# A change to a kernel

A Trainium2 kernel in raw Bass. Each change is traced through the code before it is run; then its result is given, and at the end why.

## The inputs

From the reference program:

~~~python
D_MODEL = 1024
BATCH = 1
SEQ = 256
DEPTH = 2
HEAD_DIM = 64
D_MIX = D_MODEL
D_FF = 2752
EPS = 1e-6
NEG_INF = -1e30
BLOCK = 128
CONV_CH = D_MODEL // 2
CONV_WIDTH = 31
SWA_Q_HEADS = (D_MIX - CONV_CH) // HEAD_DIM
SWA_KV_HEADS = 2
SWA_GROUP = SWA_Q_HEADS // SWA_KV_HEADS
SWA_WINDOW = 128
EVEN_IN = 2 * CONV_CH + (SWA_Q_HEADS + 2 * SWA_KV_HEADS) * HEAD_DIM
DIL_HEADS = 8
DIL_PAIRS = ((128, 1), (512, 4), (2048, 16))
POOL_CH = D_MIX - DIL_HEADS * HEAD_DIM
POOL_SIZES = (2, 4, 8, 16)
POOL_GROUP = POOL_CH // len(POOL_SIZES)
ODD_IN = 3 * DIL_HEADS * HEAD_DIM + POOL_CH
N_EVEN = (DEPTH + 1) // 2
N_ODD = DEPTH // 2
MLA_HEADS = 4
MLA_Q_RANK = 256
MLA_KV_RANK = 128
MLA_NOPE = 64
MLA_ROPE = 32
MLA_V = 64
ROPE_THETA = 10000.0
CONV_WIDTH_2 = 256
CONV_K = 3
DSA_HEADS = 4
DSA_HEAD_DIM = 64
IDX_HEADS = 8
IDX_DIM = 32
DSA_TOPK_MAX = 256
GLA_HEADS = 4
GLA_DK = 32
GLA_DV = 64
GLA_GATE_RANK = 16
GLA_TAU = 16.0
GLA_CHUNK = 64
N_BRANCH = 4
BRANCH_WIDTH = 256
def setup_inputs(seed=0):
    out = dict(first_inputs(seed))
    for name, value in second_inputs(seed + 1).items():
        if name != "x":
            out[name + "_2"] = value
    return out
def setup_inputs(seed=0):
    import zlib
    import numpy as np
    out = dict(_drawn_inputs(seed))
    spreads = {}
    factors = {'ev_ln_b': 3.139,
     'ev_q_norm_g': 4.541,
     'ev_k_norm_g': 4.591,
     'ev_sinks': 5.369,
     'od_q_norm_g': 4.733,
     'od_k_norm_g': 5.153,
     'mla_q_norm_g_2': 8.0,
     'mla_kv_norm_g_2': 5.663,
     'gla_b_gate_2': 3.865,
     'gla_norm_g_2': 3.167}
    for name, (base, spread) in spreads.items():
        noise = np.random.default_rng([zlib.crc32(name.encode()), seed]).standard_normal(out[name].shape)
        drawn = base * np.exp(spread * noise) if base else spread * noise
        out[name] = __import__('jax').numpy.asarray(drawn.astype(out[name].dtype))
    for name, factor in factors.items():
        out[name] = (out[name] * factor).astype(out[name].dtype)
    return out
~~~

## The kernel

This version passes the check below. Parts that the changes do not touch are left out, as marked.

~~~python
import itertools
from contextlib import ExitStack
import numpy as np
import concourse.bass as bass
from concourse import mybir
F32 = mybir.dt.float32
F32R = mybir.dt.float32r
I32 = mybir.dt.int32
ALU = mybir.AluOpType
ACT = mybir.ActivationFunctionType
AX = mybir.AxisListType.X
D = 1024
KD = 8
S = 256
# ... lines 15 to 27 left out
def _consts():
# ... lines 29 to 35 left out
    half = 16
# ... lines 37 to 53 left out
    first = np.concatenate(parts, axis=1)
# ... lines 55 to 77 left out
    def then_inc(self, sem, n):
        return self
# ... lines 80 to 95 left out
    def inc(self, name, *steps, by=1):
        n = self.n[name] = self.n.get(name, 0) + by
        for s in steps:
            assert not self.final or self.value[s] == (name, n), s
            assert self.final or s not in self.value, s
            self.value[s] = (name, n)
        return self.sem(name), by
    def dma(self, name, *steps):
        return self.inc(name, *steps, by=16)
    def at(self, *step):
        if not self.final:
            return None, 1
        name, n = self.value[step]
        return self.sem(name), n
# ... lines 110 to 119 left out
        before, self.had[b] = self.had.get(b), user
        return b, before
    def take_pair(self, one, two):
        at = {b: n for n, b in enumerate(self.free)}
        b = min((b for b in at if b % 2 == 0 and b + 1 in at), key=lambda b: max(at[b], at[b + 1]))
        before = []
# ... lines 126 to 135 left out
        self.e, self.unit, self.due = e, 0, 0
def weave(gens, after=None):
    live, r = list(gens), 0
    while live:
        r += 1
        for item in list(live):
            if r >= item[0]:
                try:
                    next(item[1])
                except StopIteration:
                    live.remove(item)
        if live and after is not None:
            after()
def build(nc, A, out):
    ctx = ExitStack()
    with ctx:
        K = Count(nc, ctx)
# ... lines 153 to 168 left out
        PS = ctx.enter_context(nc.psum_tensor("ps", [128, 8, 512], F32))
# ... lines 170 to 217 left out
        def plan_cols(w, c0, n):
            nk = 4 if n <= 256 else 2
            for k in range(0, KD, nk):
                plan.append(([(0, cols(w, k, k + nk, c0, c0 + n), (nk, stride(n)), 0)], nk * stride(n)))
        def plan_rows(w, rows):
            for r in rows:
                plan.append(([(0, w[r:r + 128, :], (1, 1024))], 1024))
        def plan_up(wg, wu, F):
            c = 0
            while F - c >= 256:
                plan_cols(wg, c, 256)
                plan_cols(wu, c, 256)
# ... lines 230 to 246 left out
        ev, od = A["ev_w_in"][0], A["od_w_in"][0]
        first = []
        def plan_ffn(i):
            first.append(len(plan))
            wg, wu, wd, F = ffns[i]
            plan_up(wg, wu, F)
# ... lines 253 to 264 stand in the diff
            for c in (512, 0):
                plan_cols(od, c, 512)
            for c in (1536, 1792):
                plan_cols(od, c, 256)
            plan_cols(od, 1024, 512)
            for r in (512, 768, 0, 256):
                plan_rows(A["od_w_out"][0], [r, r + 128])
        def plan_mixer2(l):
            first.append(len(plan))
            w2 = A["w_in_2"][l]
            for c, n, _ in X2:
                plan_cols(w2, c, n)
            for kind, n, h in FILL:
                if kind == "cv":
                    plan_cols(w2, 416 + 256 * n, 256)
                elif kind == "gate":
                    plan_cols(w2, 2648 + 1024 * n + 512 * h, 512)
# ... lines 282 to 288 left out
        class Ffn:
            def __init__(self, g, i, gl, coef, c):
# ... lines 291 to 296 left out
                self.sg = [sb(f"sg{i}_{j}", [128, 2, 2 * S], c=c) for j in range(2)]
                self.rows = [(self.fh[:, f, :], None if self.odd and f == self.nf - 1 else self.fl[:, f, :],
                              ("fl", g, f // 2)) for f in range(self.nf)]
        class Attend:
            def __init__(self, P, H, al, qT, kT, vN, mask, scale, dst, sink=None, mult=None, apart=False,
# ... lines 302 to 305 left out
                self.sm = [al([128, 2, 256]) for _ in range(3)]
                self.pt = [al([128, 512]) for _ in range(2)]
                self.mx = al([128, 4, 16])
        class Even:
            def __init__(self, c):
                def al(shape, n=itertools.count()):
                    return sb(f"ev_{next(n)}", shape, c=c)
                self.g, self.gl = 1, 1
                self.mh = sb("ev_mh", [128, 8, S], F32R, c)
                self.ml = sb("ev_ml", [128, 8, S], F32R, c)
# ... lines 316 to 321 left out
                self.qkv = sb("ev_qkv", [128, 2, 768], c=c)
# ... lines 323 to 330 left out
                self.sk = sb("ev_sk", [128, 8], c=c)
                self.skp = sb("ev_skp", [128, 8], c=c)
                qkv, qT, kT, hr = self.qkv, self.qT, self.kT, self.hr
                self.at = Attend("swa", 8, al, lambda h: qT[64 * (h % 2):64 * (h % 2) + 64, h // 2, :],
                                 lambda h: kT[64 * (h % 2):64 * (h % 2) + 64, 0, :],
                                 lambda kt, h: qkv[:, kt, 640 + (h % 2) * 64:704 + (h % 2) * 64],
                                 both_tiles("swa"), lambda t, h: hr[:, t, h:h + 1], self.o, sink=self.skp, apart=True, crossed=True)
                self.cwr = sb("ev_cwr", [35, 512], c=c)
                self.cwt = sb("ev_cwt", [128, GROUPS, 4, STEPS], c=c)
# ... lines 340 to 348 stand in the diff
                    return sb(f"od_{next(n)}", shape, c=c)
                self.g, self.gl = 4, 4
                self.mh = sb("od_mh", [128, 8, S], F32R, c)
                self.ml = sb("od_ml", [128, 8, S], F32R, c)
                self.u = sb("od_u", [128, 4, 16 + S], c=c)
# ... lines 354 to 356 left out
                self.qkv = sb("od_qkv", [128, 2, 1536], c=c)
# ... lines 358 to 364 left out
                qkv, qT, kT, hr = self.qkv, self.qT, self.kT, self.hr[0]
                self.at = Attend("dil", 8, al, lambda h: qT[64 * (h % 2):64 * (h % 2) + 64, h // 2, :],
                                 lambda h: kT[64 * (h % 2):64 * (h % 2) + 64, h // 2, :],
                                 lambda kt, h: qkv[:, kt, 1024 + h * 64:1088 + h * 64], both_tiles("dil"),
                                 lambda t, h: hr[:, t, h:h + 1], self.o, mult=both_tiles("mult"), apart=True,
                                 late=True)
                self.rows = [(self.mh[:, 4 + k, :], self.ml[:, 4 + k, :], ("od ml",)) for k in range(4)]
                self.rows += [(self.mh[:, k, :], self.ml[:, k, :], ("dil oT", k // 2)) for k in range(4)]
        class Mixer2:
            def __init__(self, l, g, c):
# ... lines 375 to 401 left out
                self.gq, self.gk, self.cum, self.e1, self.e2 = [al([128, S]) for _ in range(5)]
# ... lines 403 to 437 left out
        evs, ods = staged(Even), staged(Odd)
# ... lines 439 to 444 left out
        def tensor_program(e):
            side = Side(e)
# ... lines 447 to 483 left out
            def row(g):
                ps = room(("row", g))
                e.wait_ge(*K.at("diag", g))
                if g == 0:
                    e.wait_ge(*K.at("one"))
                e.matmul(ps[:, 0:256], one[:, :], dgr[:, 0, :], start=True, stop=False)
                w = e.matmul(ps[:, 0:256], one[:, :], dgr[:, 1, :], start=False, stop=True)
                w.then_inc(*K.inc("row", ("row", g)))
                done("row", g)
            def tiles(g, ps, n, nk, steps=()):
                for k0 in range(0, KD, nk):
                    u, *w = unit()
                    wh, wl = view(w[0], (nk, n)), view(w[1], (nk, n))
                    for kk in range(nk):
                        k = k0 + kk
                        h_ready(g, k)
                        for j, o in enumerate(ps):
                            sl = slice(j * 128, j * 128 + 128)
                            m = three(o, wh[:, kk, sl], wl[:, kk, sl], hTh[:, k, :], hTl[:, k, :], k == 0, k == KD - 1)
                    m.then_inc(*K.inc("prod", ("used", u), *(steps if k0 + nk == KD else ())))
                    yield
            def wide_tiles(g, ps, *steps):
                for half in range(2):
# ... lines 507 to 516 left out
                    m.then_inc(*K.inc("prod", ("used", u), *(steps if half else ())))
            def tiles_in_turn(g, ps, *steps):
                us = []
                for j in range(2):
                    sl = slice(j * 128, j * 128 + 128)
                    for half in range(2):
# ... lines 523 to 530 left out
                        if j:
                            m.then_inc(*K.inc("prod", ("used", u), *(steps if half else ())))
                    yield
            def x_cols(g, c, n):
                ps = {}
                nk = 4 if n <= 256 else 2
                for k0 in range(0, KD, nk):
                    u, *w = unit()
                    vh, vl = view(w[0], (nk, stride(n))), view(w[1], (nk, stride(n)))
                    for kk in range(nk):
                        k = k0 + kk
                        h_ready(g, k)
                        for t in range(2):
                            sl = slice(t * 128, t * 128 + 128)
                            if k == 0:
                                ps[t] = room(("in", g, c, t))
                            m = three(ps[t][:, 0:n], hTh[:, k, sl], hTl[:, k, sl], vh[:, kk, 0:n], vl[:, kk, 0:n],
                                      k == 0, k == KD - 1)
                            if k == KD - 1:
                                m.then_inc(*K.inc("prod", ("in mm", g, c, t), *([("used", u)] if t else [])))
                    if k0 + nk < KD:
                        m.then_inc(*K.inc("prod", ("used", u)))
                    yield
                for t in range(2):
                    done("in", g, c, t)
            def down(g, rows, ahead=0):
                ps = {}
                for t in range(2):
                    for n in range(2):
                        ps[t, n] = room(("dn", g, t, n))
                for k, (h, lo, step) in enumerate(rows[0:len(rows) - ahead]):
                    u, wh, wl = unit()
                    e.wait_ge(*K.at(*step))
                    last = k + 1 == len(rows)
                    for n in range(2):
                        cols_n = slice(n * 512, n * 512 + 512)
                        for t in range(2):
                            ts = slice(t * 128, t * 128 + 128)
                            if lo is None:
                                e.matmul(ps[t, n], h[:, ts], wh[:, cols_n], start=False, stop=False)
                                m = e.matmul(ps[t, n], h[:, ts], wl[:, cols_n], start=False, stop=last)
                            else:
                                m = three(ps[t, n], h[:, ts], lo[:, ts], wh[:, cols_n], wl[:, cols_n], k == 0, last)
                            steps = [("dn", g, t, n)] if last else []
                            if t and n:
                                steps.append(("used", u))
                            if steps:
                                m.then_inc(*K.inc("prod", *steps))
                            if last:
                                done("dn", g, t, n)
                        yield
# ... lines 582 to 653 left out
            def transposed(P, src, nk):
                for k0 in range(0, nk, 2):
                    ps = room((P + " oT", k0))
                    for t in range(2):
                        e.wait_ge(*K.at(P + " o", t))
                    for j in range(2):
                        for t in range(2):
                            c = (2 * j + t) * 128
                            w = e.transpose(ps[:, c:c + 128], src[:, t, (k0 + j) * 128:(k0 + j) * 128 + 128], ident)
                    w.then_inc(*K.inc("hT", (P + " oT mm", k0)))
                    done(P + " oT", k0)
            def attend(a):
                P, H = a.P, a.H
# ... lines 667 to 710 left out
                        if a.apart:
                            done(P + " sc 2", i)
                    yield
            def even(m):
# ... lines 715 to 735 stand in the diff
                        e.wait_ge(*K.at("ev u4", j0))
                        for n in range(2 * STEPS):
                            j, k = j0 + n // STEPS, n % STEPS
                            c = 256 * (n // STEPS)
# ... lines 740 to 742 left out
                            if n + 1 == 2 * STEPS:
                                w.then_inc(*K.inc("tap_mm", ("ev tap mm", j0)))
                            if n + 1 in (6, 11, 16):
                                yield
                        done("ev tap", j0)
                def swa():
                    yield
                    yield
                    yield
                    for t in range(2):
                        e.wait_ge(*K.at("in ev", g, 0, t))
                    heads_T("ev q", 128, 4, lambda h, t: m.qkv[:, t, h * 128:h * 128 + 128])
                    e.wait_ge(*K.at("ev k scaled"))
                    heads_T("ev k", 128, 1, lambda h, t: m.qkv[:, t, 512:640])
                    yield
                    e.wait_ge(*K.at("ev k T", 0))
                    yield from attend(m.at)
                    transposed("swa", m.o, 4)
                def layer_norm():
                    ps = room(("ev mean",))
                    e.wait_ge(*K.at("ev conv"))
                    for j in range(4):
                        w = e.matmul(ps[:, 0:256], C("ones"), m.acc[:, j, :], start=j == 0, stop=j == 3)
                    w.then_inc(*K.inc("ln_mm", ("ev mean mm",)))
                    done("ev mean")
                    yield
                    yield
                    ps = room(("ev var",))
                    e.wait_ge(*K.at("ev sq"))
                    for t in range(2):
                        for j in range(4):
                            w = e.matmul(ps[:, t:t + 1], m.sq[:, j, t * 128:t * 128 + 128], C("ones", 0, 1),
                                         start=j == 0, stop=j == 3)
                    w.then_inc(*K.inc("ln_mm", ("ev var mm",)))
                    done("ev var")
                    yield
                    yield
                    ps = room(("ev rs",))
                    e.wait_ge(*K.at("ev diag"))
                    for t in range(2):
# ... lines 783 to 789 stand in the diff
                for _ in x_cols(g, 512, 512):
                    pass
                for _ in x_cols(g, 0, 512):
                    pass
                row(g)
                def pool():
                    for j0 in (0, 2):
                        two_tiles = tiles_in_turn(g, room(("od u", j0)), ("od u mm", j0))
                        next(two_tiles)
                        yield
                        next(two_tiles)
                        done("od u", j0)
                        yield
                    yield from x_cols(g, 1024, 512)
                    e.wait_ge(*K.at("od pooled"))
                    e.wait_ge(*K.at("par", g))
# ... lines 806 to 811 left out
                    yield from down(g, m.rows)
                def dil():
                    yield
                    e.wait_ge(*K.at("od k scaled"))
                    heads_T("od k", 128, 4, lambda h, t: m.qkv[:, t, 512 + h * 128:640 + h * 128])
                    for t in range(2):
                        e.wait_ge(*K.at("in ev", g, 0, t))
                    heads_T("od q", 128, 4, lambda h, t: m.qkv[:, t, h * 128:h * 128 + 128])
# ... lines 820 to 823 left out
                    for _ in range(4):
                        next(turns)
# ... lines 826 to 830 left out
                    yield from turns
                    transposed("dil", m.o, 4)
                weave([(1, dil()), (1, pool())])
            def mixer2(m):
                g, P, N = m.g, m.P, m.N
                norm_T(g)
                for _ in x_cols(g, *X2[0][0:2]):
                    pass
                for _ in x_cols(g, *X2[1][0:2]):
                    pass
                row(g)
                def gates():
                    for c, n, at in X2[2:4]:
                        yield from x_cols(g, c, n)
                    for kind, n, h in FILL:
                        if kind == "cv":
                            yield from tiles_in_turn(g, room((P, "cv", n)), (P, "cv mm", n))
                            continue
                        if kind == "gate":
                            yield from x_cols(g, 2648 + 1024 * n + 512 * h, 512)
# ... lines 851 to 887 left out
                def dsa():
# ... lines 889 to 899 left out
                    for t in range(2):
                        nk = 128 * (t + 1)
                        for h0 in (0, 2):
# ... lines 903 to 905 left out
                            for j in range(2):
                                for x in range(2):
                                    rows = slice(32 * (h0 + x), 32 * (h0 + x) + 32)
# ... lines 909 to 920 left out
                def gla():
# ... lines 922 to 937 left out
                    e.wait_ge(*K.at("par", g))
# ... lines 939 to 962 left out
                    for lev in range(7):
# ... lines 964 to 970 left out
                        for half in range(2):
# ... lines 972 to 980 left out
                            w.then_inc(*K.inc("gla_mm", (P, "lev mm", lev, half)))
# ... lines 982 to 1002 left out
                def mla():
# ... lines 1004 to 1016 left out
                    for t in range(2):
                        sl = slice(t * 128, t * 128 + 128)
                        ps = room((P, "qn", t))
                        if t == 0:
                            e.wait_ge(*K.at("ev", (P, "cq", 1)))
                            e.wait_ge(*K.at("par", P, "mla"))
# ... lines 1023 to 1054 left out
        def scalar_program(e):
            side = Side(e)
# ... lines 1057 to 1068 left out
            def catch_up():
# ... lines 1070 to 1090 left out
            def x_cols(n):
                for k0 in range(0, KD, 4 if n <= 256 else 2):
                    side.due += 1
                    yield
            def by_token(g, c, n, dst, ts=(0, 1), src=lambda ps: ps):
                if c in (0, 512, X2[0][0]):
                    e.wait_ge(*K.at("rstd", g))
                for t in ts:
                    e.wait_ge(*K.at("in mm", g, c, t))
                    e.activation(dst(t), src(bk("in", g, c, t)[:, 0:n]), ACT.Copy, scale=st8[:, 4 + t:5 + t]).then_inc(
                        *K.inc("in_act", ("in ev", g, c, t), ("ev", ("in", g, c, t))))
            def down(rows):
                for k in range(len(rows)):
                    yield
                    side.due += 1
                    if k + 1 < len(rows):
                        yield
            def ffn(f):
# ... lines 1109 to 1156 left out
                side.due += 1
# ... lines 1158 to 1162 left out
            def heads_T(P, d, H, dst, scale=None):
                k = {} if scale is None else {"scale": scale}
                for h0 in range(0, H, 2):
                    m = min(2, H - h0)
                    e.wait_ge(*K.at(P + " hT", h0))
                    e.activation(dst[:, h0:h0 + m, :].rearrange("p h s -> p (h s)"), bk(P, h0)[0:d, 0:m * 256], ACT.Copy,
                                 **k).then_inc(*K.inc("heads", (P + " T", h0), ("ev", (P, h0))))
            def transposed(P, nk, dh):
                for k0 in range(0, nk, 2):
                    e.wait_ge(*K.at(P + " oT mm", k0))
                    e.activation(flat(dh[:, k0:k0 + 2, :]), bk(P + " oT", k0)[:, 0:512], ACT.Copy).then_inc(
                        *K.inc("oT", (P + " oT hi", k0)))
            def head_norm(P, src, sq, after):
                for step in after:
                    e.wait_ge(*K.at(*step))
                e.activation(sq, src, ACT.Square).then_inc(*K.inc("hn_sq", (P, "hn sq")))
            def attend(a):
                P, H = a.P, a.H
# ... lines 1181 to 1201 left out
                            l = a.mx[:, 3, 8 * t:8 * t + H]
                            e.wait_ge(*K.at(P + " sink in", t))
                            e.activation(l, l, ACT.Exp).then_inc(*K.inc("exp", (P + " sink", t)))
                    yield
            def even(m):
# ... lines 1207 to 1217 stand in the diff
                            yield
                        for j in range(2):
# ... lines 1220 to 1225 stand in the diff
                    for _ in range(4):
                        yield
                    e.wait_ge(*K.at("ev normed"))
                    for j in range(4):
                        e.activation(m.sq[:, j, :], m.acc[:, j, :], ACT.Silu, scale=m.cb[:, j, 1:2],
                                     bias=m.cb[:, j, 2:3]).then_inc(*K.inc("ln_silu"))
                    e.wait_ge(*K.now("ln_silu"))
                    e.activation(m.mh[:, 0:4, :], m.sq[:, :, :], ACT.Copy).then_inc(*K.inc("ln_silu", ("ev mh",)))
                def swa():
                    head_norm("ev q", m.qkv[:, :, 0:512], m.hq[:, :, 0:512], [("in ev", g, 0, t) for t in range(2)])
                    yield
                    head_norm("ev k", m.qkv[:, :, 512:640], m.hq[:, :, 512:640],
                              [("in ev", g, 512, t) for t in range(2)])
                    yield
                    yield
                    yield
                    e.wait_ge(*K.at("par", g))
                    e.activation(m.qg[:, 1:2], m.qg[:, 1:2], ACT.Copy, scale=-1.0).then_inc(*K.inc("less_k"))
                    heads_T("ev q", 128, 4, m.qT, m.qg[:, 0:1])
                    e.wait_ge(*K.now("less_k"))
                    heads_T("ev k", 128, 1, m.kT, m.qg[:, 1:2])
# ... lines 1247 to 1253 stand in the diff
                def project(q):
                    yield from x_cols(512)
                    by_token(g, 512 * q, 512, lambda t: m.qkv[:, t, q * 512:(q + 1) * 512])
                def norm(P, q):
                    sl = slice(512 * q, 512 * q + 512)
                    head_norm(P, m.qkv[:, :, sl], m.hq[:, :, sl], [("in ev", g, 512 * q, t) for t in range(2)])
                weave([(1, project(1))], catch_up)
                norm("od k", 1)
                weave([(1, project(0))], catch_up)
                def pool():
                    for j0 in (0, 2):
                        yield
                        split()
                        side.due += 1
                        yield
                    for k in range(3):
                        side.due += 1
                        yield
                    yield
                    by_token(g, 1024, 512, lambda t: m.qkv[:, t, 1024:1536])
                    side.due += 1
                def finish():
                    for k in range(4):
                        e.wait_ge(*K.at("od pool mm", k))
                        e.activation(m.mh[:, 4 + k, :], bk("od pool", k)[:, 0:256], ACT.Copy,
                                     scale=m.psc[:, k:k + 1]).then_inc(*K.inc("pool_hi", ("od mh", k)))
                    yield
                    yield from down(m.rows)
                def dil():
                    norm("od q", 0)
                    yield
                    e.wait_ge(*K.at("par", g))
# ... lines 1286 to 1293 left out
                    for _ in range(4):
                        next(turns)
# ... lines 1296 to 1298 left out
                    yield from turns
                    transposed("dil", 4, m.mh[:, 0:4, :])
                weave([(1, dil()), (1, pool()), (9, finish())], catch_up)
            def mixer2(m):
                g, P, N = m.g, m.P, m.N
                norm_T(m)
                def project(groups):
                    for c, n, at in groups:
                        yield from x_cols(n)
                        by_token(g, c, n, lambda t: m.nat[:, t, at:at + n], ts=(1,))
                def but_last(n):
                    for k0 in range(0, KD, 4 if n <= 256 else 2):
                        if k0:
                            side.due += 1
# ... lines 1313 to 1316 left out
                def gates():
# ... lines 1318 to 1321 left out
                    e.wait_ge(*K.at("half", g))
# ... lines 1323 to 1356 left out
                def short_conv():
                    for _ in range(4):
                        yield
                    e.wait_ge(*K.at(P, "conv y"))
                    e.activation(m.bh[:, 2:4, :], m.y[:, :, :], ACT.Copy).then_inc(*K.inc("conv_hi", (P, "conv hi")))
# ... lines 1362 to 1465 left out
            for rows, src, n in ((slice(0, 6), A["norm_g"].rearrange("l j n -> (l j) n"), 0),
                                 (slice(6, 8), A["attn_norm_g_2"], 1), (slice(8, 10), A["ffn_norm_g_2"], 2)):
                e.dma_start(grow[rows, :], src).then_inc(*K.dma("grow", *([("grow",)] if n == 2 else [])))
# ... lines 1469 to 1490 left out
        def vector_program(e):
            side = Side(e)
# ... lines 1493 to 1501 left out
            def catch_up():
# ... lines 1503 to 1521 left out
            def diag(g):
                e.wait_ge(*K.at("rstd", g))
                for t in range(2):
                    e.tensor_scalar(dgr[:, 0, 128 * t:128 * t + 128], ident, st8[:, 4 + t:5 + t], None,
                                    ALU.mult).then_inc(*K.inc("diag"))
                e.wait_ge(*K.now("diag"))
                for t in range(2):
                    stt(dgr[:, 1, 128 * t:128 * t + 128], ident, st8[:, 4 + t:5 + t],
                        dgr[:, 0, 128 * t:128 * t + 128].bitcast(F32), ALU.mult, ALU.subtract).then_inc(
                        *K.inc("diag", *([("diag", g)] if t else [])))
            def row(g):
                e.wait_ge(*K.at("row", g))
                e.tensor_copy(R22, bk("row", g)[:, 0:256].unsqueeze(1).broadcast_to([128, 2, 256])).then_inc(
                    *K.inc("R", ("R", g), ("ev", ("row", g))))
                e.wait_ge(*K.at("R", g))
            def x_cols(n):
                for k0 in range(0, KD, 4 if n <= 256 else 2):
                    side.due += 1
                    yield
# ... lines 1541 to 1548 left out
            def down(g, rows, coef):
                for k in range(len(rows)):
                    for n in range(2):
                        if k + 1 == len(rows):
                            for t in range(2):
                                residual(g, coef, t, n)
                        if n and k + 2 < len(rows):
                            side.due += 1
                        if n == 0 or k + 1 < len(rows):
                            yield
                side.due += 2
            def ffn(f):
# ... lines 1561 to 1599 left out
                def conv_weights(m):
                    e.wait_ge(*K.at("ev cw mm"))
                    ps = bk("ev cw")[:, 0:140].rearrange("p (j k) -> p j k", j=4)
                    e.tensor_scalar(m.cwt[:, :, :, :].rearrange("p q j k -> p j k q"),
                                    ps[:, :, 0:32].rearrange("p j (k q) -> p j k q", q=GROUPS), 0.5, None,
                                    ALU.mult).then_inc(*K.inc("ev_cw", ("ev taps",)))
# ... lines 1606 to 1707 left out
            def transposed(P, nk, dh, dl, *last):
                for k0 in range(0, nk, 2):
                    e.wait_ge(*K.at(P + " oT hi", k0))
# ... lines 1711 to 1721 left out
            def attend(a, between=lambda turn: None):
                P, H = a.P, a.H
# ... lines 1724 to 1726 left out
                for turn in range(H + 3):
# ... lines 1728 to 1740 left out
                    if 0 <= turn - 3 < H:
                        t, h0 = groups[turn - 3]
                        if h0 == H - 2:
# ... lines 1744 to 1746 left out
                            if a.crossed:
                                o = a.dst[:, t, :].rearrange("p (j i e) -> p i j e", j=2, i=4)
                                src = bk(P + " o", t)[:, 0:512].rearrange("p (i j e) -> p i j e", i=4, j=2)
                                rr = r.rearrange("p (i j) -> p i j", i=4).unsqueeze(3).broadcast_to([128, 4, 2, 64])
                            else:
                                o = a.dst[:, t, :].rearrange("p (h e) -> p h e", h=H)
                                src = bk(P + " o", t)[:, 0:H * 64].rearrange("p (h e) -> p h e", h=H)
                                rr = r.unsqueeze(2).broadcast_to([128, H, 64])
                            e.tensor_tensor(o, src, rr, ALU.mult).then_inc(
# ... lines 1756 to 1767 left out
                    if turn < H:
# ... lines 1769 to 1776 left out
                        if a.sink is not None and i == 0:
                            e.wait_ge(*K.at("ev less sinks"))
# ... lines 1779 to 1787 left out
                            e.wait_ge(*K.now("att_mx"))
                            e.tensor_tensor(mx[:, 3, c0:c0 + H], mx[:, 1, c0:c0 + H], a.sink[:, 0:H],
                                            ALU.subtract).then_inc(*K.inc("att_sum", (P + " sink in", t)))
                    yield
            def even(m):
# ... lines 1793 to 1817 stand in the diff
                            th, k = m.th[j], j0 + j
# ... lines 1819 to 1824 stand in the diff
                            yield
                            yield
                            yield
                        e.wait_ge(*K.at("ev tap mm", j0))
                        for j in (j0, j0 + 1):
                            c = 256 * (j - j0)
                            e.tensor_scalar(m.acc[:, j, :], bk("ev tap", j0)[:, c:c + 256], m.cb[:, j, 0:1], None,
                                            ALU.add).then_inc(
                                *K.inc("conv", *([("ev", ("ev tap", j0))] if j > j0 else []),
                                       *([("ev conv",)] if j == 3 else [])))
                def layer_norm():
# ... lines 1836 to 1845 left out
                    for t in range(2):
                        e.tensor_scalar(dg[:, t, :], ident, m.vr[:, 2 + t:3 + t], 512.0, ALU.mult,
                                        ALU.mult).then_inc(*K.inc("ln", *([("ev diag",)] if t else [])))
# ... lines 1849 to 1857 left out
                    e.wait_ge(*K.at("ev mh"))
                    e.tensor_tensor(m.ml[:, 0:4, :], m.sq[:, :, :], m.mh[:, 0:4, :].bitcast(F32),
                                    ALU.subtract).then_inc(*K.inc("ln", ("ev ml",)))
                def swa():
                    head_norm("ev q", m.hq[:, :, 0:512], m.hr[:, :, :], 8, 64, 64.0)
                    yield
                    head_norm("ev k", m.hq[:, :, 512:640], m.hk[:, :, :], 2, 64)
                    yield
                    e.wait_ge(*K.at("ev k", "hn"))
                    k = m.qkv[:, :, 512:640].rearrange("p t (j e) -> p t j e", j=2)
                    e.tensor_tensor(k, k, m.hk[:, :, :].unsqueeze(3).broadcast_to([128, 2, 2, 64]),
                                    ALU.mult).then_inc(*K.inc("hn", ("ev k scaled",)))
                    e.wait_ge(*K.at("ev q", "hn"))
                    yield
# ... lines 1872 to 1878 stand in the diff
                norm_T(m)
                weave([(1, x_cols(512))], catch_up)
                diag(g)
                head_norm("od k", m.hq[:, :, 512:1024], m.hr[1][:, :, :], 8, 64)
                def keys():
                    e.wait_ge(*K.at("od k", "hn"))
                    for t in range(2):
                        k = m.qkv[:, t, 512:1024].rearrange("p (h e) -> p h e", h=8)
                        per_head(k, m.hr[1][:, t, :], 8).then_inc(*K.inc("hn", *([("od k scaled",)] if t else [])))
                    yield
                weave([(1, x_cols(512)), (4, keys())], catch_up)
                row(g)
                def pool():
                    u, pl, w1 = m.u, m.pl, m.w1
                    for j0 in (0, 2):
                        yield
                        split()
                        e.wait_ge(*K.at("od u mm", j0))
                        e.tensor_tensor(u[:, j0:j0 + 2, 16:], two(bk("od u", j0)), R22, ALU.mult).then_inc(
                            *K.inc("run", ("ev", ("od u", j0))))
                        side.due += 1
                        yield
                    side.due += 1
                    e.wait_ge(*K.now("run"))
                    e.wait_ge(*K.at("od pad"))
                    src, k = u, 0
                    for step, n in ((1, 4), (2, 3), (4, 2), (8, 1)):
                        q, at = 4 - n, (0 if n == 4 else 3 - n)
                        e.tensor_tensor(pl[:, q, :], src[:, at, 16:], src[:, at, 16 - step:16 - step + S],
                                        ALU.add).then_inc(*K.inc("run"))
                        if n > 1:
                            dst = w1[k % 2]
                            e.tensor_tensor(dst[:, 4 - n:3, 16:], src[:, at + 1:, 16:],
                                            src[:, at + 1:, 16 - step:16 - step + S],
                                            ALU.add).then_inc(*K.inc("run"))
                            e.wait_ge(*K.now("run"))
                            src, k = dst, k + 1
                        if n % 2:
                            yield
                            side.due += 1
# ... lines 1919 to 1930 left out
                    for q in range(4):
                        e.wait_ge(*K.at("od mh", q))
                        stt(m.ml[:, 4 + q, :], bk("od pool", q)[:, 0:256], m.psc[:, q:q + 1],
                            m.mh[:, 4 + q, :].bitcast(F32), ALU.mult, ALU.subtract).then_inc(
                            *K.inc("pool_lo", ("ev", ("od pool", q)), *([("od ml",)] if q == 3 else [])))
                    side.due += 1
                    yield
                    yield from down(g, m.rows, 1.0)
# ... lines 1939 to 1959 left out
            def mixer2(m):
# ... lines 1961 to 1967 left out
                def by_token(c, n, at):
                    e.wait_ge(*K.at("in mm", g, c, 0))
                    e.wait_ge(*K.at("rstd", g))
                    e.tensor_scalar(m.nat[:, 0, at:at + n], bk("in", g, c, 0)[:, 0:n], st8[:, 4:5], None,
                                    ALU.mult).then_inc(*K.inc("in_dve", ("in ev", g, c, 0), ("ev", ("in", g, c, 0))))
# ... lines 1973 to 1980 left out
                e.tensor_scalar(st8[:, 6:8], st8[:, 4:6], 0.5, None, ALU.mult).then_inc(*K.inc("half", ("half", g)))
                weave([(1, project(X2[1:2]))], catch_up)
                row(g)
                def gates():
# ... lines 1985 to 2025 left out
                def short_conv():
# ... lines 2027 to 2038 left out
                    e.wait_ge(*K.at("par", g))
# ... lines 2040 to 2051 left out
                    e.tensor_tensor(m.y, m.y, R22, ALU.mult).then_inc(*K.inc("short", (P, "conv y")))
                    yield
                def conv_low():
                    e.wait_ge(*K.at(P, "conv hi"))
# ... lines 2056 to 2104 left out
                def gla():
# ... lines 2106 to 2210 left out
                    e.wait_ge(*K.at("par", g))
# ... lines 2212 to 2224 left out
                def mla():
# ... lines 2226 to 2262 left out
                    for dst, src in ((q4, v), (k4, k4s)):
                        e.tensor_tensor(dst[:, :, :, 64:80], src[0], src[1], ALU.subtract).then_inc(*K.inc("mla"))
                        e.tensor_tensor(dst[:, :, :, 80:96], src[2], src[3], ALU.add).then_inc(
# ... lines 2266 to 2275 left out
        def gpsimd_program(e):
# ... lines 2277 to 2312 left out
            e.memset(evs.cwr[0:1, :], 0.0).then_inc(*K.inc("pad", ("ev no tap",)))
            norm(0), even(evs), norm(2), norm(3), odd(ods), norm(5), mixer2(m0), norm(7), mixer2(m1), norm(9)
# ... lines 2315 to 2317 left out
        def sync_program(e):
            def whole_x(g):
                e.wait_ge(*K.at("x", g - 1, 1, 1))
            def load(name, *parts, steps):
                for n, (o, src) in enumerate(parts):
                    e.dma_start(o, src, allow_slow_non_contiguous=True).then_inc(
# ... lines 2324 to 2326 left out
            def even_load(m):
                whole_x(m.g)
                load("par_ev", *[(m.qg[r, i:i + 1], col(A[w][0], 1)) for r in (top, low)
                       for i, w in enumerate(("ev_q_norm_g", "ev_k_norm_g"))],
                     (m.sk[:, :], A["ev_sinks"].broadcast_to([128, 8])), steps=[("par", m.g)])
# ... lines 2332 to 2339 left out
            def shifted_load(m, j0):
                e.wait_ge(*K.at("ev pad"))
                e.wait_ge(*K.at("ev u", j0 + 1))
                n = S + 4 * (STEPS - 1)
                load(f"ev_shift_{j0}", (shift[j0:j0 + 2].rearrange("j p s -> p j s"), m.u[:, j0:j0 + 2, :]),
                     steps=[("ev shift", j0)])
                e.wait_ge(*K.at("ev shift", j0))
                load(f"ev_u4_{j0}", *[(m.u4[quarters[k], j0:j0 + 2, :, 0:n].rearrange("c j q s -> c (j q) s"),
                                       shift[j0:j0 + 2, :, 1 + k:1 + k + n].rearrange("j (q c) s -> c (j q) s", q=GROUPS))
                                      for k in range(GROUPS)], steps=[("ev u4", j0)])
            def odd_load(m):
                whole_x(m.g)
                load("par_od", (m.pw[:, :, :], A["od_pool_w"][0].rearrange("g c j -> c g j")),
# ... lines 2353 to 2355 left out
                     steps=[("par", m.g)])
            def mixer2_load(m):
# ... lines 2358 to 2362 left out
                load("par_" + m.P,
# ... lines 2364 to 2366 left out
                     (m.gng[:, :], A["gla_norm_g_2"][l].rearrange("(a n) -> a n", a=1).broadcast_to([128, 64])),
                     (m.qng[:, :], A["mla_q_norm_g_2"][l].rearrange("(k p) -> p k", p=128)),
                     (m.kng[:, :], col(A["mla_kv_norm_g_2"][l], 1)), steps=[("par", m.g)])
            def mla_load(m):
                load("mla_" + m.P, (m.wq, A["mla_w_q_up_2"][m.l].rearrange("(k p) n -> p k n", p=128)),
# ... lines 2372 to 2378 stand in the diff
                if u >= NS:
                    e.wait_ge(*K.at("lo", u - NS))
                parts, n = plan[u]
                for i, (off, src, shape, *at) in enumerate(parts):
                    dst = stage[u % NS][:, off:off + shape[0] * shape[1]]
                    if len(src.shape) == 3:
                        dst = dst.rearrange("p (a b) -> p a b", a=shape[0])
                    for c in at:
                        dst = dst[:, :, c:c + src.shape[2]]
                    if src.shape[0] == 64:
                        dst = dst[64 * i:64 * i + 64, :]
                    e.dma_start(dst, src).then_inc(
# ... lines 2391 to 2426 left out
def kernel(**inputs):
    import numpy as _np
    import concourse.bacc as _bacc
    from concourse import mybir as _mybir
    from concourse.bass_utils import run_bass_kernel_spmd as _run
# ... lines 2432 to 2443 left out
~~~

## The check

Each version is built for the chip and then run in the instruction-level simulator with its race detector on. The run must end, and the outputs must be finite and agree with the reference within bounds. A version can fail by a data race, a semaphore race, a deadlock, NaN or inf, wrong values, a read of memory that it has not written, or a refusal by the build. The simulator fills memory that was never written with NaN and refuses most reads of bytes that still belong to an earlier tile. The race detector takes semaphore waits and drains, with what follows from them, as order. Queue order serves between TensorE's matmuls and transposes, except in the row-tile case below; on another engine it does not order a compute instruction's write after an earlier compute instruction's read, whatever the distance. It also counts as data races, when nothing orders them, two engines on one PSUM bank and 32-partition quadrant, reads included; two matmuls from different row tiles of one tiling mode into one bank and quadrant; and two Pool instructions in which different Q7 cores both read or both write the same 16 partitions, the cores being counted from each operand's start partition. A wait on an engine's compute instruction covers its earlier compute instructions. Most reads of SBUF or PSUM bytes last written under another tensor's name are refused, padding included.

## Change 1, to the kernel above

~~~diff
--- before.py
+++ after.py
@@ -253,12 +253,12 @@
             plan_down(wd, F)
         def plan_even():
             first.append(len(plan))
-            plan_cols(ev, 1024, 512)
-            plan_cols(ev, 1536, 256)
             for c in (0, 256):
                 plan_cols(ev, c, 256)
                 plan_cols(ev, 512 + c, 256)
-            for r in (512, 768, 0, 256):
+            plan_cols(ev, 1024, 512)
+            plan_cols(ev, 1536, 256)
+            for r in (0, 256, 512, 768):
                 plan_rows(A["ev_w_out"][0], [r, r + 128])
         def plan_odd():
             first.append(len(plan))
@@ -340,9 +340,9 @@
                 self.wv = sb("ev_wv", [128, GROUPS, 4, STEPS], c=c)
                 self.w4 = sb("ev_w4", [128, GROUPS, 4, STEPS, 32], c=c)
                 self.cb = sb("ev_cb", [128, 4, 3], c=c)
-                self.rows = [(self.mh[:, 4 + k, :], self.ml[:, 4 + k, :], ("swa oT", k // 2))
-                             for k in range(4)]
-                self.rows += [(self.mh[:, k, :], self.ml[:, k, :], ("ev ml",)) for k in range(4)]
+                self.rows = [(self.mh[:, k, :], self.ml[:, k, :], ("ev ml",)) for k in range(4)]
+                self.rows += [(self.mh[:, 4 + k, :], self.ml[:, 4 + k, :], ("swa oT", k // 2))
+                              for k in range(4)]
         class Odd:
             def __init__(self, c):
                 def al(shape, n=itertools.count()):
@@ -715,21 +715,21 @@
                 g = m.g
                 norm_T(g)
                 def products():
-                    heads = x_cols(g, 0, 512)
-                    for _ in range(3):
-                        next(heads)
-                        yield
-                    next(heads)
-                    row(g)
-                    yield
-                    yield from heads
-                    yield from x_cols(g, 512, 256)
                     for j0 in (0, 2):
                         ps = [room(("ev u", j0 + j)) for j in range(2)]
                         yield from tiles(g, [b[:, 0:256] for b in ps], 256, 4)
-                        yield from tiles(g, [b[:, 256:512] for b in ps], 256, 4, [("ev u mm", j0)])
+                        gates = tiles(g, [b[:, 256:512] for b in ps], 256, 4, [("ev u mm", j0)])
+                        next(gates)
+                        yield
+                        next(gates)
+                        if not j0:
+                            row(g)
                         for j in range(2):
                             done("ev u", j0 + j)
+                        yield
+                    yield from x_cols(g, 0, 512)
+                    yield from x_cols(g, 512, 256)
+                def conv():
                     e.wait_ge(*K.at("ev w4"))
                     for j0 in (0, 2):
                         ps = room(("ev tap", j0))
@@ -783,7 +783,7 @@
                         w = e.matmul(ps[:, t * 128:t * 128 + 128], C("ones"), dg[:, t, :], start=True, stop=True)
                     w.then_inc(*K.inc("ln_mm", ("ev rs mm",)))
                     done("ev rs")
-                weave([(1, products()), (7, swa()), (23, down(g, m.rows)), (22, layer_norm())])
+                weave([(1, products()), (11, conv()), (15, swa()), (24, down(g, m.rows)), (18, layer_norm())])
             def odd(m):
                 g = m.g
                 norm_T(g)
@@ -1207,11 +1207,6 @@
                 g = m.g
                 norm_T(m)
                 def products():
-                    yield from x_cols(512)
-                    by_token(g, 0, 512, lambda t: m.qkv[:, t, 0:512].rearrange("p (i j e) -> p j i e", i=4, j=2),
-                             src=lambda ps: ps.rearrange("p (j i e) -> p j i e", j=2, i=4))
-                    yield from x_cols(256)
-                    by_token(g, 512, 256, lambda t: m.qkv[:, t, 512:768])
                     for j0 in (0, 2):
                         for _ in range(4):
                             side.due += 1
@@ -1220,6 +1215,11 @@
                             th = m.th[j][:, 256:512]
                             e.wait_ge(*K.at("ev u scaled", j0 + j))
                             e.activation(th, th, ACT.Tanh, scale=0.5).then_inc(*K.inc("ev_tanh", ("ev tanh", j0 + j)))
+                    yield from x_cols(512)
+                    by_token(g, 0, 512, lambda t: m.qkv[:, t, 0:512].rearrange("p (i j e) -> p j i e", i=4, j=2),
+                             src=lambda ps: ps.rearrange("p (j i e) -> p j i e", j=2, i=4))
+                    yield from x_cols(256)
+                    by_token(g, 512, 256, lambda t: m.qkv[:, t, 512:768])
                 def layer_norm():
                     e.wait_ge(*K.at("ev centred"))
                     e.activation(m.sq[:, :, :], m.acc[:, :, :], ACT.Square).then_inc(*K.inc("ln_sq", ("ev sq",)))
@@ -1247,7 +1247,7 @@
                     yield
                     yield from attend(m.at)
                     transposed("swa", 4, m.mh[:, 4:8, :])
-                weave([(1, products()), (6, swa()), (23, down(m.rows)), (22, layer_norm())], catch_up)
+                weave([(1, products()), (14, swa()), (24, down(m.rows)), (18, layer_norm())], catch_up)
             def odd(m):
                 g = m.g
                 norm_T(m)
@@ -1793,25 +1793,19 @@
                 g = m.g
                 norm_T(m)
                 def products():
-                    for n in range(4):
-                        side.due += 1
-                        if n == 1:
-                            diag(g)
-                        if n == 3:
-                            row(g)
-                        yield
-                    e.wait_ge(*K.at("par", g))
-                    e.tensor_scalar(m.skp[:, :].rearrange("p (i j) -> p i j", i=4),
-                                    m.sk[:, :].rearrange("p (j i) -> p i j", j=2), -1.0, None,
-                                    ALU.mult).then_inc(*K.inc("ev_cw", ("ev less sinks",)))
-                    yield from x_cols(256)
                     for j0 in (0, 2):
                         for half in range(4):
                             side.due += 1
+                            if half == 1 and not j0:
+                                diag(g)
+                            if half == 3 and not j0:
+                                row(g)
                             yield
                         e.wait_ge(*K.at("ev u mm", j0))
                         for j in range(2):
                             th, k = m.th[j], j0 + j
+                            if j0:
+                                e.wait_ge(*K.at("ev u", k - 2))
                             e.tensor_tensor(two(th[:, :]), two(bk("ev u", k)), R22, ALU.mult).then_inc(
                                 *K.inc("ev_u", ("ev u scaled", k), ("ev", ("ev u", k))))
                         for j in range(2):
@@ -1819,6 +1813,12 @@
                             e.wait_ge(*K.at("ev tanh", k))
                             stt(m.u[:, k, PAD:], th[:, 256:512], 1.0, th[:, 0:256], ALU.add, ALU.mult).then_inc(
                                 *K.inc("ev_u", ("ev u", k)))
+                    e.wait_ge(*K.at("par", g))
+                    e.tensor_scalar(m.skp[:, :].rearrange("p (i j) -> p i j", i=4),
+                                    m.sk[:, :].rearrange("p (j i) -> p i j", j=2), -1.0, None,
+                                    ALU.mult).then_inc(*K.inc("ev_cw", ("ev less sinks",)))
+                    yield from x_cols(512)
+                    yield from x_cols(256)
                 def conv():
                     for j0 in (0, 2):
                         if j0:
@@ -1872,7 +1872,7 @@
                     yield
                     yield from attend(m.at)
                     transposed("swa", 4, m.mh[:, 4:8, :], m.ml[:, 4:8, :])
-                weave([(1, products()), (7, swa()), (18, conv()), (23, down(g, m.rows, 1.0)), (22, layer_norm())],
+                weave([(1, products()), (15, swa()), (14, conv()), (24, down(g, m.rows, 1.0)), (18, layer_norm())],
                       catch_up)
             def odd(m):
                 g = m.g
@@ -2372,7 +2372,7 @@
                      (m.wkv, A["mla_w_kv_up_2"][m.l]), steps=[("par", m.P, "mla")])
             before = {first[1] + 10: (even_load, evs), first[0] + 30: (filter_load, evs),
                       **{first[0] + 44 + k: (taps_load, evs, k) for k in range(GROUPS)},
-                      first[1] + 20: (shifted_load, evs, 0), first[2] + 2: (shifted_load, evs, 2), first[4] + 10: (odd_load, ods),
+                      first[1] + 14: (shifted_load, evs, 0), first[1] + 18: (shifted_load, evs, 2), first[4] + 10: (odd_load, ods),
                       first[6] + 10: (mixer2_load, m0), first[6] + 34: (mla_load, m0),
                       first[8] + 10: (mixer2_load, m1), first[8] + 34: (mla_load, m1)}
             def unit(u):
~~~

### Trace

1. The hunks in order.
- `plan_even`: the weight units become conv columns (8 units), `1024,512` (4), `1536,256` (2), then `w_out` rows 0, 256, 512, 768.
- `Even.rows`: the `("ev ml",)` rows come first, the `("swa oT", k // 2)` rows last.
- TensorE `products`: the `ev u` tiles come first, `row(g)` follows the fourth unit, and the taps move into a new generator `conv`. Starts: conv 11, swa 15, down 24, layer_norm 18.
- ScalarE `products`: the Tanh part precedes both `by_token` calls. Starts: swa 14, down 24, layer_norm 18.
- VectorE `products`: `diag` and `row` move into the `j0` loop, a wait on `("ev u", k - 2)` is added, and the `skp` write moves later. Starts: swa 15, conv 14, down 24, layer_norm 18.
- Sync `before`: `shifted_load` moves to units `first[1] + 14` and `first[1] + 18`.

2. Do the plan and the consumers agree? `plan_cols` with n = 256 has `nk = 4`, so two units; n = 512 has `nk = 2`, so four. Relative to `first[1]`: units 0-1 are columns 0:256, 2-3 are 512:768, 4-5 are 256:512, 6-7 are 768:1024, 8-11 the queries, 12-13 keys and values. `plan_rows` makes one unit per row block, so 14-21 are rows 0, 128, ..., 896. TensorE takes two units in each `tiles` call (8), four in `x_cols(g, 0, 512)`, two in `x_cols(g, 512, 256)`, and eight in `down`. Row block k meets `mh[:, k]` for k = 0..7, as the new `rows` list orders it. `side.due` gains 4 + 4 + 4 + 2 = 14 on ScalarE and on VectorE, the old total.

3. TensorE by round. `tiles` yields after each unit. Rounds 1-3 issue units 0-2. Round 4 issues unit 3, which carries `("ev u mm", 0)` because `k0 + nk == KD`, then `row(g)`. Rounds 5-8 issue units 4-7, rounds 9-12 units 8-11. Round 13 runs `done("in", g, 0, t)` and unit 12, round 14 unit 13, round 15 `done("in", g, 512, t)`. `conv` starts in round 11, yields at n + 1 = 6, 11, 16, and reaches `e.wait_ge(*K.at("ev u4", j0))` for j0 = 2 in round 14, after unit 13, since `products` is listed first.

4. Can the first tap wait be met? In round 11 TensorE issues unit 10, then waits on `("ev u4", 0)`. That step comes from `shifted_load(evs, 0)`, keyed to unit `first[1] + 14`. In the sync queue it stands behind the loads of units up to 13, and each load does `if u >= NS: e.wait_ge(*K.at("lo", u - NS))`. So sync needs `("lo", 13 - NS)`. The value of `NS`, the split code and the loop over `before` are left out. TensorE has marked units up to 10 as `("used", u)`, so a split of unit 13 - NS can only be held by slots already released. Its place in the VectorE and ScalarE programs follows `side.due`: VectorE reaches 13 - NS at most 12 by round 12 and starts `conv` only in round 14. Another wait, `("ev u", 1)`, is issued by VectorE in round 5 and needs only `("ev u mm", 0)`, `row` and `("ev tanh", 1)` from ScalarE round 5. No printed wait in this chain points past TensorE round 11.

5. The second tap wait. `shifted_load(evs, 2)` stands before unit 18, behind loads 14-17, which need `("lo", 17 - NS)`. TensorE waits in round 14 with units up to 13 used. `products` raises `due` to 14 on both splitting engines in round 14. Units past the 14 that `products` makes due get their `due` from `down`, at round 24 or from lines left out. With NS ≥ 4 the needed step is at most `("lo", 13)`. With NS of 3 or less it would be a split that may sit behind round 24, and TensorE would block for ever. The old key `first[1] + 20` needed `("lo", 19 - NS)` while `down` had not begun, since the taps preceded round 23; that needed step lies two units further on than the new one. This bounds the risk from the printed old lines but the order of `catch_up` is left out. VectorE `conv` waits on `("ev tap mm", 0)` from round 14, which TensorE increments in its round 14 before the j0 = 2 wait.

6. `row` and `diag`. VectorE issues `diag(g)` in round 2, after `rstd`. TensorE waits on `("diag", g)` in round 4. VectorE `row(g)` waits on `("row", g)` in round 4, after `due` reaches 4, writes `R22`, and waits on `("R", g)`. Both `ev u` scalings read `R22` later. Whether the split of unit 3 is emitted before that wait rests on `catch_up`; the old code had the same indices 1 and 3 against a TensorE `row(g)` after the fourth unit, and `odd` issues its `row(g)` after both `x_cols` loops. The order is unchanged in unit count.

7. Reuse of `m.th[j]` at j0 = 2. The write `tensor_tensor(two(th[:, :]), ...)` follows the VectorE read in `stt` for k - 2. The new `e.wait_ge(*K.at("ev u", k - 2))` orders it: for k = 2 the step `("ev u", 0)`, for k = 3 `("ev u", 1)`, both issued in round 5. That `stt` had waited on `("ev tanh", k)`, so the ScalarE accesses are covered too.

8. `skp`. The write follows `e.wait_ge(*K.at("par", g))` in round 9. `even_load` stands before unit 10, behind loads that need `("lo", 9 - NS)`, all due by round 8. `attend` waits on `("ev less sinks",)` before reading. Closed.

9. `qkv` and `swa`. ScalarE runs `by_token(g, 0, ...)` in round 13, waiting on `("in mm", g, 0, t)` from TensorE round 12, which needs unit 11 and so passes the tap wait of step 4 first. `by_token(g, 512, ...)` runs in round 15, before the second `swa` step of that round, whose `head_norm` waits on `("in ev", g, 512, t)`. That needs TensorE unit 13 only. All three `swa` starts shift by 8 (7→15, 6→14, 7→15), so their relative order is kept.

10. `layer_norm` and `down`. TensorE `conv` ends in round 17 and `layer_norm` waits on `("ev conv",)` in round 18. VectorE `conv` waits on `("ev tap mm", 2)` after three yields from round 14, and is listed before `layer_norm`. All three engines start `layer_norm` at 18. ScalarE yields four times and writes `mh[:, 0:4]` near round 22; `down` waits on `("ev ml",)` in round 24. Row 4 is reached in round 32, two yields per row, and needs `("swa oT", 0)`. TensorE `swa` enters `attend` in round 19; with about H + 3 = 11 turns it ends near round 30, and `swa` is listed before `down`. The exact turn count on TensorE is left out.

11. PSUM banks. `down` takes four banks in round 24 while `attend` is at about its sixth turn. `odd` also overlaps `down` with `attend`. The mean, variance and `ev rs` banks are taken in rounds 18, 20, 22. The allocator and the rooms in `attend` are left out, so the total cannot be formed.

12. Weighing. No printed line gives a certain fault. The possible ones, in order met: a hang at `("ev u4", 2)` if `NS` is small, a shortage of banks at round 24, a hang at `("swa oT", 0)`. The riskiest new access is the rewrite of `m.th[j]` at j0 = 2, closed by `e.wait_ge(*K.at("ev u", k - 2))`. The forecast is a pass.

Verdict before the run: it passes the check (chance of passing: 66 in 100).

### Result

The version passed the check. It also gave the right result on a Trainium2 chip.

## Why change 1 passed

A near version failed with a data race:

~~~text
RaceCondition: Single-core race (core 0)
WRITE(ev_th0) without proper synchronization with prior op READ(ev_th0) which is DVE instruction #193, but this WRITE is only synchronized with DVE instructions through #192.
Prior Instruction I-14692 : DVE TensorScalarPtr wait:S[s_ev_tanh]>=1 out=[dt.float32@ev_u_set+32:[[1152, 128], [1, 256]]] in=[dt.float32@ev_th0_set+256:[[512, 128], [1, 256]], 1, dt.float32@ev_th0_set:[[512, 128], [1, 256]]] op0=AluOpType.add reverse0=False op1=AluOpType.mult reverse1=False apply_transpose=False is_tensor_scalar_addr=False is_scalar_tensor_tensor=True is_tensor_tensor_scan=False negate_second_output=False  update:S[s_ev_u]++1
[cut]
~~~

From that version to this one:

~~~diff
--- before.py
+++ after.py
@@ -1805,4 +1805,6 @@
                         for j in range(2):
                             th, k = m.th[j], j0 + j
+                            if j0:
+                                e.wait_ge(*K.at("ev u", k - 2))
                             e.tensor_tensor(two(th[:, :]), two(bk("ev u", k)), R22, ALU.mult).then_inc(
                                 *K.inc("ev_u", ("ev u scaled", k), ("ev", ("ev u", k))))
~~~

The tightest place is the reuse of `m.th[j]` in the VectorE `products`. At `j0 = 2`, `e.tensor_tensor(two(th[:, :]), two(bk("ev u", k)), R22, ALU.mult)` overwrites the buffer that the VectorE `stt(m.u[:, k, PAD:], th[:, 256:512], 1.0, th[:, 0:256], ...)` read for `k - 2`. The check's rule decides it: outside TensorE, queue order does not order a compute instruction's write after an earlier compute instruction's read; a semaphore wait does. `e.wait_ge(*K.at("ev u", k - 2))` supplies that order, since the `stt` increments `("ev u", k)`: `k = 2` waits on `("ev u", 0)`, `k = 3` on `("ev u", 1)`.

The near version lacks only these two lines. Its message names the read: I-14692, DVE instruction #193, waits on `s_ev_tanh` >= 1, reads `ev_th0` at both halves and updates `s_ev_u`, so it is the `stt` for `k = 0`. The write's own line is cut from the message. Among the printed lines, the next write of `m.th[0]` after that `stt` is the `tensor_tensor` at `k = 2`, and the added wait stands directly before it.

The old kernel had the same pair without this wait. It passed, so some other wait ordered the pair; which one cannot be read from the printed lines. It likely came from `swa`, which began in round 7 on VectorE and so ran between the `stt` (round 11) and the rewrite (round 15). Now `swa` begins in round 15, after the `stt` (round 5) and the rewrite (round 9). Whether the near version harms a chip is not run.

The trace in hindsight. Step 7 decided it: it named the rewrite of `m.th[j]`, the `stt` read and the closing wait, which match the near version's message.

One claim is false. Step 5 says that TensorE increments `("ev tap mm", 0)` in its round 14. The increment at `n + 1 == 2 * STEPS` stands before the yield at `n + 1 = 16`, so with 16 steps per pair it is issued in round 13, and round 14 begins with `done("ev tap", j0)` and the `j0 = 2` wait; the conclusion stands.

Steps 4, 5, 6, 10 and 11 rested on left-out lines: `NS`, `catch_up`, the TensorE `attend` turns and the bank allocator. The pass settles those doubts for this build: no hang at `("ev u4", 2)` or `("swa oT", 0)`, and enough banks for `down`.

To carry over. When generators in a raw Bass kernel are reordered, check every scratch buffer that a loop reuses on VectorE or ScalarE: the second trip's write needs a semaphore wait or an explicit drain that covers the first trip's last read, even on the same engine, because an indirect order in the old schedule may have gone.
